# A change to a kernel

A Trainium2 kernel in raw Bass. Each change is traced through the code before it is run; then its result is given, and at the end why.

## The inputs

From the reference program:

~~~python
D_MODEL = 1024
BATCH = 1
SEQ = 128
DEPTH = 2
DEC_BATCH = 1
DEC_SEQ = 256
PAST_LEN = 128
GRID_W = 64
N_EVEN = (DEPTH + 1) // 2
N_ODD = DEPTH // 2
LRU_WIDTH = D_MODEL // 2
LRU_HEADS = 8
LRU_BLOCK = LRU_WIDTH // LRU_HEADS
LRU_C = 8.0
LRU_CONV = 4
SC_WIDTH = D_MODEL // 2
SC_CONV = 3
IN_WIDTH = 2 * LRU_WIDTH + 3 * SC_WIDTH
N_HEADS = 16
HEAD_DIM = D_MODEL // N_HEADS
WIN_R = 8
WIN_C = 16
Q_BLOCK = 128
D_FF = 2816
N_EXPERTS = 8
TOP_K = 2
EPS = 1e-6
NEG_INF = -1e30
kernel_name = "hybrid_diffusion_rglru_shortconv_natten_moe_step"
~~~

The reference program's inputs, by name, type and shape:

~~~text
x_prompt: float32 [1, 128, 1024]
x_sample: float32 [1, 256, 1024]
state_lru: float32 [1, 1, 2, 512]
cache_k: float32 [1, 1, 16, 128, 64]
cache_v: float32 [1, 1, 16, 128, 64]
c: float32 [1, 1024]
c_ctx: float32 [1024]
norm1_g: float32 [2, 1024]
norm2_g: float32 [2, 1024]
w_mod: float32 [2, 1024, 6144]
b_mod: float32 [2, 6144]
w_in: float32 [1, 1024, 2560]
lru_conv_w: float32 [1, 4, 512]
lru_conv_b: float32 [1, 512]
lru_wa: float32 [1, 2, 8, 64, 64]
lru_ba: float32 [1, 2, 512]
lru_wx: float32 [1, 2, 8, 64, 64]
lru_bx: float32 [1, 2, 512]
lru_lam: float32 [1, 2, 512]
sc_conv_w: float32 [1, 3, 512]
sc_conv_b: float32 [1, 512]
w_out: float32 [1, 1024, 1024]
ffn_w_gate: float32 [1, 1024, 2816]
ffn_w_up: float32 [1, 1024, 2816]
ffn_w_down: float32 [1, 2816, 1024]
w_qkv: float32 [1, 1024, 3072]
w_o: float32 [1, 1024, 1024]
rpb: float32 [1, 16, 15, 31]
w_router: float32 [1, 1024, 8]
moe_w_gate: float32 [1, 8, 1024, 2816]
moe_w_up: float32 [1, 8, 1024, 2816]
moe_w_down: float32 [1, 8, 2816, 1024]
final_g: float32 [1024]
~~~

## The kernel

This version passes the check below. Parts that the changes do not touch are left out, as marked.

~~~python
from contextlib import ExitStack
import numpy as np
import concourse.bass as bass
from concourse import mybir
F32 = mybir.dt.float32
F32R = mybir.dt.float32r
I32 = mybir.dt.int32
U32 = mybir.dt.uint32
ALU = mybir.AluOpType
ACT = mybir.ActivationFunctionType
AX_X = mybir.AxisListType.X
P = 128
D = 1024
KC = D // P
T_PROMPT, T_SAMPLE = 128, 256
TILES = (T_PROMPT + T_SAMPLE) // P
GRID_W = 64
HEADS, HD = 16, 64
WIN_C, RPB_R, RPB_C = 16, 15, 31
LRU_W = 512
LC = LRU_W // P
LRU_C = 8.0
D_FF = 2816
SF = 256
WIDTH = [SF] * (D_FF // SF - 1) + [SF // 2] * 2
START = [sum(WIDTH[:j]) for j in range(len(WIDTH))]
STEPS = len(WIDTH)
PIECES = 4
EXPERTS = 8
EPS = 1e-6
NEG = -1e30
GAP = 2
W = T_PROMPT + GAP + T_SAMPLE
S0 = T_PROMPT + GAP
TOK = [0, S0, S0 + P]
SLOT = 6144
SLOTS = 3
UNIT = 2048
SPLIT = 2 * 2 * KC * 2 * SF
COL = {}
def columns():
    at = 0
    for name, n in (("c", 8), ("c_ctx", 8), ("norm1", 16),
                    ("norm2", 16), ("conv_w", 16), ("conv_b", 4), ("ba", 8), ("bx", 8), ("lam", 8),
                    ("sc_w", 12), ("sc_b", 4), ("state", 8)):
        COL[name] = at
        at += n
    return at
N_COLS = columns()
assert N_COLS <= P
MODS = 6 * D
GROUP = 4 * 256
SHIFT_SCALE = 2 * KC
C_ID, C_BEFORE, C_ONES, C_MASK, C_NEG, C_IOTA = 0, 128, 256, 384, 448, 512
C_TOKEN, C_EXP, C_ROW = C_IOTA + 384, C_IOTA + 387, C_IOTA + 395
N_CONST = C_ROW + 8
WORK = 18560
# ... lines 58 to 74 left out
def hybrid_step(nc, consts, x_prompt, x_sample, state_lru, cache_k, cache_v, c, c_ctx, norm1_g, norm2_g,
# ... lines 76 to 80 left out
    with ctx:
        def sb(name, shape, dt=F32):
            return ctx.enter_context(nc.sbuf_tensor(name, shape, dt))
        def sem(name):
            return ctx.enter_context(nc.semaphore(name))
        hn_rows = nc.dram_tensor("hn_rows", (P * TILES, D), F32, kind="Internal").ap()
        mod_rows = nc.dram_tensor("mod_rows", (2, 2 * MODS), F32, kind="Internal").ap()
        y_rows = nc.dram_tensor("y_rows", (EXPERTS * P * TILES + P, D), F32, kind="Internal").ap()
        ring = sb("ring", [P, SLOTS, SLOT])
        mod_extra = sb("mod_extra", [P, UNIT])
        k_sb = sb("k_sb", [P, N_CONST])
        vec_rows = sb("vec_rows", [P, 2, P])
# ... lines 93 to 98 left out
        stats = sb("stats", [P, 8, 4])
# ... lines 100 to 102 left out
        with ExitStack() as first:
            work = first.enter_context(nc.sbuf_tensor("work", [P, WORK], F32))
            xn = first.enter_context(nc.sbuf_tensor("xn", [P, KC * W], F32))
            hn_t = first.enter_context(nc.sbuf_tensor("hn_t", [P, KC, W], F32))
# ... lines 107 to 111 left out
        def at(off, *dims):
            n = int(np.prod(dims))
            v = work[:, off:off + n]
            if len(dims) == 2:
                v = v.rearrange("p (a b) -> p a b", a=dims[0])
            if len(dims) == 3:
                v = v.rearrange("p (a b c) -> p a b c", a=dims[0], b=dims[1])
            return v
        ident = k_sb[:, C_ID:C_ID + P]
        before = k_sb[:, C_BEFORE:C_BEFORE + P]
        ones = k_sb[:, C_ONES:C_ONES + P]
        xn_tok = xn[:, 0:TILES * D].rearrange("p (t d) -> p t d", t=TILES)
        y_t = xn[:, :].rearrange("p (c w) -> p c w", c=KC)
        PW = W + 3
# ... lines 126 to 145 left out
        bias = at(0, HEADS * 6, GRID_W)
        o = HEADS * 6 * GRID_W
        q_t = at(o, KC, W)
        kk_t = at(o + KC * W, KC, W)
        v_tok = at(o + 2 * KC * W, TILES, D)
        o += 2 * KC * W + TILES * D
        kc_t = at(o, KC, P)
        vc = at(o + D, D)
        s_buf = mod_extra[:, 0:768].rearrange("p (a b) -> p a b", a=2)
        p_buf = mod_extra[:, 768:1536].rearrange("p (a b) -> p a b", a=2)
# ... lines 156 to 162 left out
        def step_buffers(off):
            return at(off, SF), at(off + SF, SF), at(off + 2 * SF, 2, P)
# ... lines 165 to 193 left out
        ps = ctx.enter_context(nc.psum_tensor("ps", [P, 8, 512], F32))
        s_const, s_x, s_vec, s_bd, s_cache, s_bias, s_router = (sem("ld_" + n) for n in
            ("const", "x", "vec", "bd", "cache", "bias", "router"))
# ... lines 197 to 207 left out
        mod_copied, mod_bias_in, mod_row_ok, mod_stored, mod_in = (sem("mod_" + n) for n in
            ("copied", "bias_in", "row_ok", "stored", "rows_in"))
        gains_ok = sem("gains_ok")
        ssq_ok, std_ok, xn_ok = sem("ssq_ok"), sem("std_ok"), sem("xn_ok")
        var_ok = sem("var_ok")
        nt_done = sem("norm_turned")
        hn_dve, hn_act = sem("hn_dve"), sem("hn_act")
# ... lines 215 to 222 left out
        out_ps, res_ok = sem("mix_product"), sem("residual_ok")
# ... lines 224 to 229 left out
        qk_ps, qk_ok, v_ps, v_ok = sem("qk_ps"), sem("qk_ok"), sem("v_ps"), sem("v_ok")
# ... lines 231 to 246 left out
        qk_dve, ctx_d, ot_d, ffn_ps = sem("qk_dve_ok"), sem("ctx_dve_ok"), sem("o_t_dve"), sem("ffn_ps")
# ... lines 248 to 250 left out
        F_IN, F_OUT, F_FFN = 0, 5, 7
        F_QKV = F_FFN + STEPS
        F_O = F_QKV + 6
        F_MOE = F_O + 2
        n_dma = [1] * F_FFN + [2] * STEPS + [1] * (F_MOE - F_QKV)
        def slot_of(n):
            return n % SLOTS
        def filled(n):
            return 16 * sum(n_dma[m] for m in range(n + 1) if m % SLOTS == n % SLOTS)
        def frees(n):
            return n == F_OUT or n == F_O
        def last_use(n):
            if frees(n):
                return ring_free[slot_of(n)], sum(frees(m) for m in range(n + 1) if m % SLOTS == n % SLOTS)
            if n < F_OUT:
                return pj, first_item["xcvbg"[n]] + 4
            if F_FFN <= n < F_QKV:
                return lo_ok, PIECES * (n - F_FFN + 1)
            if F_QKV <= n < F_QKV + 4:
                return qk_ps, 4 * (n - F_QKV + 1)
            if F_QKV + 4 <= n < F_O:
                return v_ps, 3 * (n - F_QKV - 3)
            return out_ps, TILES * {F_OUT + 1: 1, F_O + 1: 3}[n]
        TURNS = STEPS // SLOTS
        BASE_FULL = [16 * sum(n_dma[m] for m in range(F_MOE) if m % SLOTS == s) for s in range(SLOTS)]
        def mod_slot(s):
            return mod_extra[:, :] if s == 3 else ring[:, s, 2 * UNIT:3 * UNIT]
        def slab(n):
            return ring[:, slot_of(n), 0:4096].rearrange("p (k f) -> p k f", k=KC)
        def gate_up_raw(s, j):
            return ring[:, s, 0:4096].rearrange("p (g x) -> p g x", g=2)[:, :, 0:KC * WIDTH[j]]\
                .rearrange("p g (k f) -> p g k f", k=KC)
        def down_raw(s, j):
            return ring[:, s, 4096:4096 + WIDTH[j] // P * D].rearrange("p (f d) -> p f d", d=D)
        def split_piece(j, s, part, n):
            k = slice(n * KC // PIECES, (n + 1) * KC // PIECES)
            return (gate_up_raw(s, j)[:, :, k, :],
                    split[:, j % 2, part, k, 0:2 * WIDTH[j]].rearrange("p k (g f) -> p g k f", g=2))
        def cols_of(j):
            return slice(START[j], START[j] + WIDTH[j])
        kview = "(k p) f -> p k f"
        IN_ORDER = [0, 3, 4, 2, 1]
        QKV_ORDER = [2, 3, 0, 1, 4, 5]
        MOD_SPLIT = [(0, 2), (2, 4), (4, 6), (6, 8), (8, 10), (10, 12)]
        items = []
        for g, (kind, eng) in enumerate((("x", "d"), ("c", "a"), ("gate", "a"), ("v", "d"), ("b", "a"), ("g", "a"))):
            for m in range(16 if kind == "gate" else 4):
# ... lines 298 to 300 left out
        for kind, m, eng in items:
# ... lines 302 to 304 left out
        for n, (kind, m, eng) in enumerate(items):
            first_item.setdefault(kind, n)
        PB = 6
        units = [(t, h) for t in (1, 2, 0) for h in range(HEADS)]
        def reverse(v):
            return v.rearrange("p (t q) -> p t q", t=2)[:, :, ::-1]
        def by_tile(v):
            return v.rearrange("p (t q) -> p t q", t=2)
        block = ctx.enter_context(nc.Block())
        @block.sync
        def _(sp):
            def fill(n, dst, src):
                if n >= SLOTS:
                    sp.wait_ge(*last_use(n - SLOTS))
                sp.dma_start(dst, src).then_inc(ring_full[slot_of(n)], 16)
            def mod_group(src, g, first):
                for s in range(4):
                    if not first:
                        sp.wait_ge(mod_used, g * 4 + (s - 3))
                    sp.dma_start(mod_slot(s).rearrange("p (k f) -> p k f", k=KC),
                                 src(s)).then_inc(mod_full[s], 16)
            w0, w1 = (w_mod[l].rearrange(kview, p=P) for l in range(2))
            mod_group(lambda s: w0[:, :, s * 256:(s + 1) * 256], 0, True)
            mod_group(lambda s: w0[:, :, (4 + s) * 256:(5 + s) * 256], 1, False)
            win = w_in[0].rearrange(kview, p=P)
            for f in range(5):
                g = IN_ORDER[f]
                fill(F_IN + f, slab(F_IN + f), win[:, :, g * 512:(g + 1) * 512])
                lo, hi = MOD_SPLIT[f + 1]
                wl, off = (w0, 0) if hi <= 6 else (w1, 6)
                with sp.Fori(lo, hi) as g:
                    mod_group(lambda s: wl[:, :, bass.ds(((g - off) * 4 + s) * 256, 256)], g, False)
# ... lines 337 to 370 left out
            def gate_up_fill(e, j):
                s = slot_of(F_MOE + j)
                for g, wt in enumerate((wge, wue)):
                    sp.dma_start(gate_up_raw(s, j)[:, g], wt[:, bass.ds(e, 1), :, cols_of(j)]
                                 .rearrange("p e k f -> p (e k) f")).then_inc(ring_full[s], 16)
            def down_fill(e, j):
                s = slot_of(F_FFN + j)
                sp.dma_start(down_raw(s, j), wde[:, bass.ds(e, 1), START[j] // P:(START[j] + WIDTH[j]) // P]
                             .rearrange("p e f d -> p (e f) d")).then_inc(down_full[s], 16)
# ... lines 380 to 418 left out
            def ordered(ins):
                n_chain[0] += 1
                ins.then_inc(chain_p, 1)
                pool.wait_ge(chain_p, n_chain[0])
# ... lines 423 to 429 left out
            def load_mod_bias(g):
                pool.dma_start(mod_bias, bias_rows[g * GROUP:(g + 1) * GROUP].partition_broadcast(2))\
                    .then_inc(mod_bias_in, 16)
            def load_mod_rows(a, b, count):
                pool.wait_ge(mod_stored, 16 * count)
                for g in range(2):
                    pool.dma_start(vec_rows[0:b - a, g, :],
                                   mod_rows[g, a * P:b * P].rearrange("(r p) -> r p", p=P)).then_inc(mod_in, 16)
# ... lines 438 to 459 left out
            def gather(k, col):
                table = (idx_a, idx_b)[k]
                pool.tensor_copy(idx_now[:, k:k + 1], table[:, col]).then_inc(idx_ok[k], 1)
            def gather_rows(k):
                pool.indirect_dma_start(
                    out=xg[k], out_offset=None, in_=hn_rows,
                    in_offset=bass.IndirectOffsetOnAxis(ap=idx_now[:, k:k + 1], axis=0),
                ).then_inc(gathered[k], 16)
# ... lines 468 to 488 left out
        def _(act):
            n_chain = [0]
            def ordered(ins):
                n_chain[0] += 1
                ins.then_inc(chain_a, 1)
                act.wait_ge(chain_a, n_chain[0])
# ... lines 495 to 523 left out
            act.activation(cond[:, :, 1], cols[:, COL["c"]:COL["c"] + 8], ACT.Silu).then_inc(cond_ok, 1)
            def mod_out(*groups):
                for g in groups:
                    if g:
                        act.wait_ge(mod_stored, 16 * g)
                    for hf in range(2):
                        act.wait_ge(mod_used, 4 * g + 2 * hf + 2)
                        act.activation(mod_row[:, 512 * hf:512 * hf + 512], ps[0:2, 6 + hf, :],
                                       ACT.Copy).then_inc(mod_copied, 1)
            def squares(n):
                if n == 0:
                    act.wait_ge(s_x, 32)
                else:
                    act.wait_ge(res_ok, n * TILES)
                for t in range(TILES):
                    act.activation(xn_tok[:, t, :], x[:, t, :], ACT.Square,
                                   accum_out=stats[:, n, t:t + 1]).then_inc(ssq_ok, 1)
            def norm(n):
                if n:
                    squares(n)
                act.wait_ge(var_ok, n + 1)
                act.activation(stats[:, n, 0:3], stats[:, n, 0:3], ACT.Sqrt).then_inc(std_ok, 1)
                if n == 4:
                    return
                act.wait_ge(gains_ok, n + 1)
                base = (n // 2) * 48 + (n % 2) * 24
                for ci in range(KC):
                    if ci % 2:
                        act.wait_ge(nt_done, n * KC + ci + 1)
                        for g, (lo, hi, plo) in enumerate(((0, T_PROMPT, 0), (S0, W, P))):
                            ins = act.activation(hn_t[:, ci, lo:hi], ps[:, ci, plo:plo + hi - lo], ACT.Identity,
                                                 bias=modv[:, base + ci, g:g + 1], scale=gains[:, ci, g:g + 1])
                        ins.then_inc(hn_act, 1)
            def gate_in(n):
                at_ = (n // 2) * MODS + (3 * (n % 2) + 2) * D
                if n:
                    act.wait_ge(res_ok, n * TILES)
                else:
                    act.wait_ge(mod_stored, 16 * (2 * MODS // GROUP))
                for g in range(2):
                    act.dma_start(gate_b[:, g, :], mod_rows[g, at_:at_ + D].partition_broadcast(P)).then_inc(gb_ok, 16)
            act.sem_inc(mod_copied, 2)
            squares(0)
            mod_out(0, 1)
            norm(0)
            act.wait_ge(lam_e, 1)
            act.activation(lamz, lamz, ACT.Exp).then_inc(lam_e, 1)
            mods_before = {"c": (2, 3), "gate": (4, 5), "g": (8, 9)}
            for n, (kind, m, eng) in enumerate(items):
                if eng != "a":
                    continue
# ... lines 575 to 591 left out
                if kind == "gate" and m == 15:
                    act.wait_ge(lam_ok, 1)
                    for d in range(2):
                        if d:
                            act.wait_ge(mix_ok, 1)
                        act.wait_ge(ev_a, [v for (s, v), it in zip(ev_n, items) if it[:2] == ("gate", 15)][0])
                        for ch in range(LC):
                            act.activation(dec[:, ch, :], gr[d][:, ch, :], ACT.Exp,
# ... lines 600 to 603 left out
                        ins.then_inc(tanh_ok, 1)
                        act.wait_ge(m_ok, d + 1)
                        act.activation(gr[d], gr[d], ACT.Sqrt).then_inc(root_ok, 1)
                        mod_out(6 + d)
            mod_out(10, 11)
            gate_in(0)
            act.wait_ge(zero_ok, 1)
            busy = [y_rows[(e * TILES + 1) * P:(e + 1) * TILES * P, :] for e in range(EXPERTS)]
# ... lines 612 to 616 left out
            def split_high(j, s):
                for n in range(PIECES):
                    raw, high = split_piece(j, s, 0, n)
                    act.activation(high, raw, ACT.Copy).then_inc(hi_ok, 1)
            def split_high_ffn(j):
                n = F_FFN + j
                act.wait_ge(ring_full[slot_of(n)], filled(n))
                split_high(j, slot_of(n))
            act.wait_ge(y_ok, 1)
            act.wait_ge(st_t, 1)
            split_high_ffn(0)
            split_high_ffn(1)
            norm(1)
            act.wait_ge(nt_done, 2 * KC)
            act.wait_ge(hn_dve, 2 * 4)
            act.wait_ge(hn_act, 2 * 4)
            for t in range(TILES):
                act.activation(hn_hi[:, :, TOK[t]:TOK[t] + P], hn_t[:, :, TOK[t]:TOK[t] + P],
                               ACT.Copy).then_inc(hx_hi, 1)
            gate_in(1)
            def silu(k, j, count, buf):
                act.wait_ge(gu_ready[k], count + 1)
                act.activation(buf[0][:, 0:WIDTH[j]], ps[:, 0, 0:WIDTH[j]], ACT.Silu).then_inc(silu_ok[k], 1)
            for j in range(STEPS):
# ... lines 641 to 646 left out
            for n in range(16):
                if n % 2:
                    act.wait_ge(qk_ps, n + 1)
                    m = n % 8
                    if n < 8:
                        act.activation(kk_t[:, m, :], ps[:, n % 6, 0:W], ACT.Copy).then_inc(qk_ok, 1)
                    else:
                        act.activation(q_t[:, m, 0:P], ps[:, n % 6, 0:P], ACT.Copy, scale=HD ** -0.5)
                        act.activation(by_tile(q_t[:, m, S0:W]), reverse(ps[:, n % 6, S0:W]), ACT.Copy,
                                       scale=HD ** -0.5).then_inc(qk_ok, 1)
            for n in range(6):
                if n % 2:
                    act.wait_ge(v_ps, n + 1)
                    f, t = n // 3, n % 3
                    act.activation(v_tok[:, t, f * 512:(f + 1) * 512], ps[:, n, :], ACT.Copy).then_inc(v_ok, 1)
            act.wait_ge(v_ok, 3)
            act.wait_ge(v_dve_ok, 3)
            act.dma_start(new_v[0, 0].rearrange("h s d -> s h d"),
                          v_tok[:, 0, :].rearrange("p (h d) -> p h d", h=HEADS)).then_inc(st_kv, 16)
            act.wait_ge(kt_ok, 1)
            act.dma_start(new_k[0, 0].rearrange("h s d -> s h d"),
# ... lines 668 to 714 left out
            def turned_in(k, count):
                act.wait_ge(xg_turned[k], count)
                for hf in range(2):
                    ins = act.activation(xg_hi[k][:, 4 * hf:4 * hf + 4, :],
                                         ps[:, 6 + hf, :].rearrange("p (a b) -> p a b", a=4), ACT.Copy)
                ins.then_inc(xgt_a[k], 1)
# ... lines 721 to 731 left out
                def split_ahead(j, of_round):
                    s = slot_of(F_MOE + j)
                    act.wait_ge(ring_full[s], of_round * (32 * TURNS) + (BASE_FULL[s] + 32 * (j // SLOTS + 1)))
                    split_high(j, s)
# ... lines 736 to 777 left out
        def _(dve):
            n_chain = [0]
            def ordered(ins):
                n_chain[0] += 1
                ins.then_inc(chain_d, 1)
                dve.wait_ge(chain_d, n_chain[0])
            def col(name, n):
                return cols[:, COL[name] + n:COL[name] + n + 1]
            def mod_columns(a, b, bank):
                dve.wait_ge(vec_t, 2 if a == 0 else 3)
                dve.tensor_copy(modv[:, a:b, :],
                                ps[:, bank, 0:2 * P].rearrange("p (g m) -> p m g", g=2)[:, 0:b - a, :]).then_inc(mod_ok, 1)
            def set_gains(n):
                base = (n // 2) * 48 + (n % 2) * 24 + 8
                name = ("norm1", "norm2")[n % 2]
                g0 = COL[name] + 8 * (n // 2)
                if n:
                    dve.wait_ge(hn_act, 4 * n)
                dve.scalar_tensor_tensor(out=gains[:, :, :], in0=modv[:, base:base + 8, :], scalar=1.0,
                                         in1=cols[:, g0:g0 + 8].unsqueeze(2).to_broadcast([P, 8, 2]),
                                         op0=ALU.add, op1=ALU.mult).then_inc(gains_ok, 1)
            def norm(n):
                if n < 4:
                    set_gains(n)
                dve.wait_ge(ssq_ok, TILES * (n + 1))
                st = stats[:, n, 0:3]
                dve.tensor_scalar(st, st, 1.0 / D, EPS, ALU.mult, ALU.add).then_inc(var_ok, 1)
                dve.wait_ge(std_ok, n + 1)
                ordered(dve.reciprocal(st, st))
                if n == 4:
                    return
                for t in range(TILES):
                    dve.tensor_scalar(xn_tok[:, t, :], x[:, t, :], stats[:, n, t:t + 1], None, ALU.mult).then_inc(xn_ok, 1)
                base = (n // 2) * 48 + (n % 2) * 24
                dve.wait_ge(gains_ok, n + 1)
                for ci in range(0, KC, 2):
                    dve.wait_ge(nt_done, n * KC + ci + 1)
                    for g, (lo, hi, plo) in enumerate(((0, T_PROMPT, 0), (S0, W, P))):
                        ins = dve.tensor_scalar(hn_t[:, ci, lo:hi], ps[:, ci, plo:plo + hi - lo],
                                                gains[:, ci, g:g + 1], modv[:, base + ci, g:g + 1], ALU.mult, ALU.add)
                    ins.then_inc(hn_dve, 1)
            def residual(n, bank):
                dve.wait_ge(gb_ok, 32 * (n + 1))
                for t in range(TILES):
                    dve.wait_ge(out_ps, n * TILES + t + 1)
                    for hf in range(2):
                        lo, hi = hf * 512, hf * 512 + 512
                        b = ps[:, bank(t, hf), :]
                        dve.tensor_tensor(b, b, gate_b[:, min(t, 1), lo:hi], ALU.mult).then_inc(chain_d, 1)
                        n_chain[0] += 1
                    dve.wait_ge(chain_d, n_chain[0])
                    for hf in range(2):
                        lo, hi = hf * 512, hf * 512 + 512
                        ins = dve.tensor_tensor(x[:, t, lo:hi], x[:, t, lo:hi], ps[:, bank(t, hf), :], ALU.add)
                        if hf == 0:
                            n_chain[0] += 1
                            ins.then_inc(chain_d, 1)
                        else:
                            ins.then_inc(res_ok, 1)
            dve.wait_ge(vec_t, 1)
            dve.tensor_copy(cols[:, 0:N_COLS], ps[:, 0, 0:N_COLS]).then_inc(cols_ok, 1)
            dve.wait_ge(cols_ok, 1)
            lam = cols[:, COL["lam"]:COL["lam"] + 2 * LC]
            ordered(dve.scalar_tensor_tensor(out=lamz, in0=lam, scalar=-1.0, in1=lam, op0=ALU.mult, op1=ALU.min))
            dve.tensor_scalar(lamp, lam, -1.0, 0.0, ALU.mult, ALU.max).then_inc(lam_e, 1)
            mod_columns(0, SHIFT_SCALE, 6)
            dve.wait_ge(mod_ok, 1)
            dve.wait_ge(s_x, 32)
            norm(0)
            dve.wait_ge(lam_e, 2)
# ... lines 848 to 920 left out
            dve.tensor_copy(st_rows[0:8, :], ps[0:8, 7, 0:P]).then_inc(st_r, 1)
            def split_low(j, s, count, pieces):
                for n in pieces:
                    raw, high = split_piece(j, s, 0, n)
                    _, low = split_piece(j, s, 1, n)
                    dve.wait_ge(hi_ok, count + (n + 1))
                    dve.tensor_tensor(low, raw, high.bitcast(F32), ALU.subtract).then_inc(lo_ok, 1)
            def split_low_ffn(j, pieces):
                split_low(j, slot_of(F_FFN + j), PIECES * j, pieces)
            for j in range(2):
                split_low_ffn(j, range(PIECES))
            mod_columns(SHIFT_SCALE, 96, 6)
            residual(0, lambda t, hf: 3 * hf + t)
            dve.wait_ge(mod_ok, 2)
            norm(1)
            dve.wait_ge(nt_done, 2 * KC)
            for t in range(TILES):
                tok = slice(TOK[t], TOK[t] + P)
                dve.wait_ge(hx_hi, t + 1)
                dve.tensor_tensor(hn_lo[:, :, tok], hn_t[:, :, tok], hn_hi[:, :, tok].bitcast(F32),
                                  ALU.subtract).then_inc(hx_lo, 1)
            def hidden(k, j, count, buf):
                w = WIDTH[j]
                dve.wait_ge(silu_ok[k], count + 1)
                dve.tensor_tensor(buf[1][:, 0:w], buf[0][:, 0:w], ps[:, 0, w:2 * w], ALU.mult).then_inc(h_ok[k], 1)
            def hidden_turned(k, j, count, buf):
                w = WIDTH[j]
                dve.wait_ge(h_turned[k], count + 1)
                dve.tensor_copy(buf[2][:, 0:w // P, :], ps[:, 1, 0:w].rearrange("p (f t) -> p f t", t=P))\
                    .then_inc(ht_ok[k], 1)
# ... lines 951 to 956 left out
                    hidden_turned(k, j, j, ffn_buf)
                    if ahead:
                        split_low_ffn(j + 2, range(PIECES // 2, PIECES))
            residual(1, lambda t, hf: 2 + 2 * t + hf)
            norm(2)
            for n in range(0, 16, 2):
                dve.wait_ge(qk_ps, n + 1)
                m = n % 8
                if n < 8:
                    dve.tensor_copy(kk_t[:, m, :], ps[:, n % 6, 0:W]).then_inc(qk_dve, 1)
                else:
                    dve.tensor_scalar(q_t[:, m, 0:P], ps[:, n % 6, 0:P], HD ** -0.5, None, ALU.mult)
                    dve.tensor_scalar(by_tile(q_t[:, m, S0:W]), reverse(ps[:, n % 6, S0:W]), HD ** -0.5, None,
                                      ALU.mult).then_inc(qk_dve, 1)
            dve.wait_ge(kt_ps, 1)
            dve.tensor_copy(k_out, ps[:, 6:8, :].rearrange("p a b -> p (a b)")).then_inc(kt_ok, 1)
            for n in range(0, 6, 2):
                dve.wait_ge(v_ps, n + 1)
                f, t = n // 3, n % 3
                dve.tensor_copy(v_tok[:, t, f * 512:(f + 1) * 512], ps[:, n, :]).then_inc(v_dve_ok, 1)
            dve.wait_ge(ctx_t, 1)
            dve.tensor_copy(kc_t[:, 0:4, :], ps[:, 6, :].rearrange("p (a b) -> p a b", a=4)).then_inc(ctx_d, 1)
            dve.wait_ge(bias_ok, 1)
            for u, (t, h) in enumerate(units):
# ... lines 981 to 1077 left out
            def turned_in(k, count):
                dve.wait_ge(xgt_a[k], count)
                for hf in range(2):
                    c_ = slice(4 * hf, 4 * hf + 4)
                    ins = dve.tensor_tensor(xg_lo[k][:, c_, :], ps[:, 6 + hf, :].rearrange("p (a b) -> p a b", a=4),
                                            xg_hi[k][:, c_, :].bitcast(F32), ALU.subtract)
                ins.then_inc(xgt_d[k], 1)
# ... lines 1085 to 1090 left out
                def split_ahead(j, of_round, pieces):
                    split_low(j, slot_of(F_MOE + j), of_round * (PIECES * STEPS) + PIECES * (STEPS + j), pieces)
# ... lines 1093 to 1124 left out
            for t in range(TILES):
# ... lines 1126 to 1129 left out
                ordered(dve.tensor_tensor(a, a, gate_b[:, min(t, 1), :], ALU.mult))
                dve.tensor_tensor(x[:, t, :], x[:, t, :], a, ALU.add).then_inc(res_ok, 1)
            dve.wait_ge(res_ok, 4 * TILES)
            norm(4)
            dve.wait_ge(s_fin, 16)
# ... lines 1135 to 1138 left out
        def _(pe):
            def turn(dst, src):
                return pe.transpose(dst, src, ident[0:src.shape[0], 0:src.shape[0]])
            def norm(n):
                pe.wait_ge(xn_ok, TILES * (n + 1))
                for ci in range(KC):
                    for t in range(TILES):
                        ins = turn(ps[:, ci, t * P:(t + 1) * P], xn_tok[:, t, ci * P:(ci + 1) * P])
                    ins.then_inc(nt_done, 1)
            def hn_ready(n):
                pe.wait_ge(hn_dve, 4 * (n + 1))
                pe.wait_ge(hn_act, 4 * (n + 1))
            def mod_groups(lo, hi):
                with pe.Fori(lo, hi) as g:
                    for s in range(4):
                        if s % 2 == 0:
                            pe.wait_ge(mod_copied, g * 2 + (s // 2 + 1))
                        pe.wait_ge(mod_full[s], g * 16 + 16)
                        wt = mod_slot(s).rearrange("p (k f) -> p k f", k=KC)
                        for k in range(KC):
                            ins = pe.matmul(ps[0:2, 6 + s // 2, (s % 2) * 256:(s % 2 + 1) * 256], cond[:, k, :],
                                            wt[:, k, :], start=(k == 0), stop=(k == KC - 1))
                        ins.then_inc(mod_used, 1)
            def turn_mod_rows(n_rows, count):
                pe.wait_ge(mod_in, count)
                for g in range(2):
                    ins = turn(ps[:, 6, g * P:g * P + n_rows], vec_rows[0:n_rows, g, :])
                ins.then_inc(vec_t, 1)
            def full(n):
                pe.wait_ge(ring_full[slot_of(n)], filled(n))
            pe.wait_ge(s_const, 16)
            pe.wait_ge(s_vec, 16 * 12)
            turn(ps[:, 0, 0:N_COLS], vec_rows[0:N_COLS, 0, :]).then_inc(vec_t, 1)
            pe.wait_ge(cond_ok, 2)
            mod_groups(0, 2)
            turn_mod_rows(SHIFT_SCALE, 32)
            pe.wait_ge(mod_ok, 1)
            norm(0)
            hn_ready(0)
            pe.wait_ge(gap_ok, 3)
            fill_n = {"x": 0, "c": 1, "v": 2, "b": 3, "g": 4}
            after = {"x": (2, 4), "c": (4, 6), "v": (6, 8), "b": (8, 10), "g": (10, 12)}
            for n, (kind, m, eng) in enumerate(items):
                if n >= PB:
                    pe.wait_ge(*ev_n[n - PB])
                if kind == "gate":
                    if n == first_item["gate"]:
                        pe.wait_ge(s_bd, 16 * 8)
                    pe.wait_ge(xc_ok, m % 4 + 1)
                    pe.matmul(ps[:, n % PB, 0:W], bd[:, m, :], xc[:, m % 4, :], start=True, stop=True).then_inc(pj, 1)
                    continue
                f = fill_n[kind]
# ... lines 1191 to 1194 left out
                                    start=(k == 0), stop=(k == KC - 1))
                ins.then_inc(pj, 1)
                if m == 3:
                    mod_groups(*after[kind])
            def product(n_sub, base_fill, lhs, bank):
                for f in range(2):
                    n = base_fill + f
                    full(n)
                    for t in range(TILES):
                        for k in range(KC):
                            ins = pe.matmul(ps[:, bank(t, f), :], lhs[:, k, TOK[t]:TOK[t] + P], slab(n)[:, k, :],
                                            start=(k == 0), stop=(k == KC - 1))
                        if f == 1:
                            ins.then_inc(out_ps, 1)
                    if f == 0:
                        ins.then_inc(ring_free[slot_of(n)], 1)
                        if n == F_OUT:
                            turn_mod_rows(96 - SHIFT_SCALE, 64)
            pe.wait_ge(ev_a, ev_n[-1][1])
            pe.wait_ge(st_ok, 2)
            pe.wait_ge(mod_copied, 2 + 2 * (2 * MODS // GROUP))
            turn(ps[0:8, 7, 0:P], st8).then_inc(st_t, 1)
            pe.wait_ge(y_ok, 1)
            product(0, F_OUT, y_t, lambda t, f: 3 * f + t)
            def gate_up(j, hi, lo, k):
                w = WIDTH[j]
                for c_ in range(KC):
                    for n, (xt, part) in enumerate(((hi, 0), (hi, 1), (lo, 0))):
                        ins = pe.matmul(ps[:, 0, 0:2 * w], xt(c_), split[:, j % 2, part, c_, 0:2 * w],
                                        start=(c_ == 0 and n == 0), stop=(c_ == KC - 1 and n == 2))
                ins.then_inc(gu_ready[k], 1)
            def turn_hidden(k, j, count, buf):
                pe.wait_ge(h_ok[k], count + 1)
                for f in range(WIDTH[j] // P):
                    ins = turn(ps[:, 1, f * P:(f + 1) * P], buf[1][:, f * P:(f + 1) * P])
                ins.then_inc(h_turned[k], 1)
            def down(s, j, k, count, buf):
                pe.wait_ge(ht_ok[k], count + 1)
                last = WIDTH[j] // P - 1
                for f in range(last + 1):
                    for hf in range(2):
                        ins = pe.matmul(ps[:, 2 + 2 * k + hf, :], buf[2][:, f, :],
                                        down_raw(s, j)[:, f, hf * 512:(hf + 1) * 512],
                                        start=(j == 0 and f == 0), stop=(j == STEPS - 1 and f == last))
                return ins
# ... lines 1240 to 1299 left out
            for u in range(n_units + 2):
                if u < n_units:
# ... lines 1302 to 1304 left out
                        pe.wait_ge(s_ok, 2 * (u - 1))
                    q = q_t[r:r + 64, ci, TOK[t]:TOK[t] + P]
                    if t:
                        pe.matmul(ps[:, u % 2, 0:256], q, kk_t[r:r + 64, ci, S0:W], start=True, stop=True)
                        ins = pe.matmul(ps[:, u % 2, 256:384], q, kc_t[r:r + 64, ci, :], start=True, stop=True)
                    else:
                        ins = pe.matmul(ps[:, u % 2, 0:P], q, kk_t[r:r + 64, ci, 0:P], start=True, stop=True)
                    ins.then_inc(sc_ps, 1)
# ... lines 1313 to 1376 left out
            def turn_gathered(k, count):
                pe.wait_ge(gathered[k], count)
                for c_ in range(KC):
                    ins = turn(ps[:, 6 + c_ // 4, (c_ % 4) * P:(c_ % 4 + 1) * P], xg[k][:, c_ * P:(c_ + 1) * P])
                ins.then_inc(xg_turned[k], 1)
# ... lines 1382 to 1424 left out
_INS = ['x_prompt', 'x_sample', 'state_lru', 'cache_k', 'cache_v', 'c', 'c_ctx', 'norm1_g', 'norm2_g', 'w_mod', 'b_mod',
# ... lines 1426 to 1428 left out
_OUTS = [(1, 128, 1024), (1, 256, 1024), (1, 1, 2, 512), (1, 1, 16, 128, 64), (1, 1, 16, 128, 64)]
def kernel(**inputs):
# ... lines 1431 to 1434 left out
    args = [nc.dram_tensor("shape_constants_dram", (P, N_CONST), F32, kind="ExternalInput").ap()]
    for name in _INS:
        a = np.ascontiguousarray(inputs[name])
        arrays[f"in_{name}_dram"] = a
        args.append(nc.dram_tensor(f"in_{name}_dram", a.shape, mybir.dt.from_np(a.dtype), kind="ExternalInput").ap())
    for i, shape in enumerate(_OUTS):
        args.append(nc.dram_tensor(f"out_{i}_dram", shape, F32, kind="ExternalOutput").ap())
# ... lines 1442 to 1445 left out
~~~

## The check

Each version is built for the chip and then run in the instruction-level simulator with its race detector on. The run must end, and the outputs must be finite and agree with the reference within bounds. A version can fail by a data race, a semaphore race, a deadlock, NaN or inf, wrong values, a read of memory that it has not written, or a refusal by the build. The simulator fills memory that was never written with NaN and refuses most reads of bytes that still belong to an earlier tile.

## Change 1, to the kernel above

~~~diff
--- before.py
+++ after.py
@@ -146,10 +146,10 @@
         bias = at(0, HEADS * 6, GRID_W)
         o = HEADS * 6 * GRID_W
         q_t = at(o, KC, W)
-        kk_t = at(o + KC * W, KC, W)
-        v_tok = at(o + 2 * KC * W, TILES, D)
+        kk_t = at(o + KC * W, KC, W + P)
+        kc_t = kk_t[:, :, W:W + P]
+        v_tok = at(o + 2 * KC * W + D, TILES, D)
         o += 2 * KC * W + TILES * D
-        kc_t = at(o, KC, P)
         vc = at(o + D, D)
         s_buf = mod_extra[:, 0:768].rearrange("p (a b) -> p a b", a=2)
         p_buf = mod_extra[:, 768:1536].rearrange("p (a b) -> p a b", a=2)
@@ -208,7 +208,8 @@
         mod_copied, mod_bias_in, mod_row_ok, mod_stored, mod_in = (sem("mod_" + n) for n in
             ("copied", "bias_in", "row_ok", "stored", "rows_in"))
         gains_ok = sem("gains_ok")
-        ssq_ok, std_ok, xn_ok = sem("ssq_ok"), sem("std_ok"), sem("xn_ok")
+        ssq_ok, std_ok, rms_ok = sem("ssq_ok"), sem("std_ok"), sem("rms_ok")
+        xn_ok, xn_act = sem("xn_ok"), sem("xn_act_ok")
         var_ok = sem("var_ok")
         nt_done = sem("norm_turned")
         hn_dve, hn_act = sem("hn_dve"), sem("hn_act")
@@ -291,7 +292,7 @@
         kview = "(k p) f -> p k f"
         IN_ORDER = [0, 3, 4, 2, 1]
         QKV_ORDER = [2, 3, 0, 1, 4, 5]
-        MOD_SPLIT = [(0, 2), (2, 4), (4, 6), (6, 8), (8, 10), (10, 12)]
+        MOD_SPLIT = {"x": (4, 6), "c": (6, 8), "v": (8, 10), "b": (10, 12), "g": ()}
         items = []
         for g, (kind, eng) in enumerate((("x", "d"), ("c", "a"), ("gate", "a"), ("v", "d"), ("b", "a"), ("g", "a"))):
             for m in range(16 if kind == "gate" else 4):
@@ -325,12 +326,15 @@
                                  src(s)).then_inc(mod_full[s], 16)
             w0, w1 = (w_mod[l].rearrange(kview, p=P) for l in range(2))
             mod_group(lambda s: w0[:, :, s * 256:(s + 1) * 256], 0, True)
-            mod_group(lambda s: w0[:, :, (4 + s) * 256:(5 + s) * 256], 1, False)
+            with sp.Fori(1, 4) as g:
+                mod_group(lambda s: w0[:, :, bass.ds((g * 4 + s) * 256, 256)], g, False)
             win = w_in[0].rearrange(kview, p=P)
             for f in range(5):
                 g = IN_ORDER[f]
                 fill(F_IN + f, slab(F_IN + f), win[:, :, g * 512:(g + 1) * 512])
-                lo, hi = MOD_SPLIT[f + 1]
+                if not MOD_SPLIT["xcvbg"[f]]:
+                    continue
+                lo, hi = MOD_SPLIT["xcvbg"[f]]
                 wl, off = (w0, 0) if hi <= 6 else (w1, 6)
                 with sp.Fori(lo, hi) as g:
                     mod_group(lambda s: wl[:, :, bass.ds(((g - off) * 4 + s) * 256, 256)], g, False)
@@ -531,12 +535,18 @@
                         act.activation(mod_row[:, 512 * hf:512 * hf + 512], ps[0:2, 6 + hf, :],
                                        ACT.Copy).then_inc(mod_copied, 1)
             def squares(n):
-                if n == 0:
-                    act.wait_ge(s_x, 32)
-                else:
-                    act.wait_ge(res_ok, n * TILES)
                 for t in range(TILES):
-                    act.activation(xn_tok[:, t, :], x[:, t, :], ACT.Square,
+                    if n == 0:
+                        act.wait_ge(s_x, 32)
+                    else:
+                        act.wait_ge(res_ok, (n - 1) * TILES + t + 1)
+                    if n in (0, 4):
+                        dropped = xn_tok[:, t, :]
+                    else:
+                        dropped = mod_extra[:, (t % 2) * D:(t % 2 + 1) * D]
+                        if t == 2:
+                            act.wait_ge(ssq_ok, TILES * n + 1)
+                    act.activation(dropped, x[:, t, :], ACT.Square,
                                    accum_out=stats[:, n, t:t + 1]).then_inc(ssq_ok, 1)
             def norm(n):
                 if n:
@@ -545,6 +555,10 @@
                 act.activation(stats[:, n, 0:3], stats[:, n, 0:3], ACT.Sqrt).then_inc(std_ok, 1)
                 if n == 4:
                     return
+                act.wait_ge(rms_ok, n + 1)
+                act.activation(xn_tok[:, 1, :], x[:, 1, :], ACT.Copy, scale=stats[:, n, 1:2]).then_inc(xn_act, 1)
+                if n == 0:
+                    mod_out(3)
                 act.wait_ge(gains_ok, n + 1)
                 base = (n // 2) * 48 + (n % 2) * 24
                 for ci in range(KC):
@@ -564,11 +578,11 @@
                     act.dma_start(gate_b[:, g, :], mod_rows[g, at_:at_ + D].partition_broadcast(P)).then_inc(gb_ok, 16)
             act.sem_inc(mod_copied, 2)
             squares(0)
-            mod_out(0, 1)
+            mod_out(0, 1, 2)
             norm(0)
             act.wait_ge(lam_e, 1)
             act.activation(lamz, lamz, ACT.Exp).then_inc(lam_e, 1)
-            mods_before = {"c": (2, 3), "gate": (4, 5), "g": (8, 9)}
+            mods_before = {"c": (4, 5), "gate": (6, 7), "g": (10, 11)}
             for n, (kind, m, eng) in enumerate(items):
                 if eng != "a":
                     continue
@@ -604,8 +618,7 @@
                         ins.then_inc(tanh_ok, 1)
                         act.wait_ge(m_ok, d + 1)
                         act.activation(gr[d], gr[d], ACT.Sqrt).then_inc(root_ok, 1)
-                        mod_out(6 + d)
-            mod_out(10, 11)
+                        mod_out(8 + d)
             gate_in(0)
             act.wait_ge(zero_ok, 1)
             busy = [y_rows[(e * TILES + 1) * P:(e + 1) * TILES * P, :] for e in range(EXPERTS)]
@@ -625,7 +638,6 @@
             act.wait_ge(y_ok, 1)
             act.wait_ge(st_t, 1)
             split_high_ffn(0)
-            split_high_ffn(1)
             norm(1)
             act.wait_ge(nt_done, 2 * KC)
             act.wait_ge(hn_dve, 2 * 4)
@@ -633,6 +645,7 @@
             for t in range(TILES):
                 act.activation(hn_hi[:, :, TOK[t]:TOK[t] + P], hn_t[:, :, TOK[t]:TOK[t] + P],
                                ACT.Copy).then_inc(hx_hi, 1)
+            split_high_ffn(1)
             gate_in(1)
             def silu(k, j, count, buf):
                 act.wait_ge(gu_ready[k], count + 1)
@@ -649,7 +662,7 @@
                     act.wait_ge(qk_ps, n + 1)
                     m = n % 8
                     if n < 8:
-                        act.activation(kk_t[:, m, :], ps[:, n % 6, 0:W], ACT.Copy).then_inc(qk_ok, 1)
+                        act.activation(kk_t[:, m, 0:W], ps[:, n % 6, 0:W], ACT.Copy).then_inc(qk_ok, 1)
                     else:
                         act.activation(q_t[:, m, 0:P], ps[:, n % 6, 0:P], ACT.Copy, scale=HD ** -0.5)
                         act.activation(by_tile(q_t[:, m, S0:W]), reverse(ps[:, n % 6, S0:W]), ACT.Copy,
@@ -803,10 +816,11 @@
                 st = stats[:, n, 0:3]
                 dve.tensor_scalar(st, st, 1.0 / D, EPS, ALU.mult, ALU.add).then_inc(var_ok, 1)
                 dve.wait_ge(std_ok, n + 1)
-                ordered(dve.reciprocal(st, st))
+                dve.reciprocal(st, st).then_inc(rms_ok, 1)
+                dve.wait_ge(rms_ok, n + 1)
                 if n == 4:
                     return
-                for t in range(TILES):
+                for t in (0, 2):
                     dve.tensor_scalar(xn_tok[:, t, :], x[:, t, :], stats[:, n, t:t + 1], None, ALU.mult).then_inc(xn_ok, 1)
                 base = (n // 2) * 48 + (n % 2) * 24
                 dve.wait_ge(gains_ok, n + 1)
@@ -816,9 +830,9 @@
                         ins = dve.tensor_scalar(hn_t[:, ci, lo:hi], ps[:, ci, plo:plo + hi - lo],
                                                 gains[:, ci, g:g + 1], modv[:, base + ci, g:g + 1], ALU.mult, ALU.add)
                     ins.then_inc(hn_dve, 1)
-            def residual(n, bank):
+            def residual(n, bank, tiles=range(TILES)):
                 dve.wait_ge(gb_ok, 32 * (n + 1))
-                for t in range(TILES):
+                for t in tiles:
                     dve.wait_ge(out_ps, n * TILES + t + 1)
                     for hf in range(2):
                         lo, hi = hf * 512, hf * 512 + 512
@@ -840,7 +854,7 @@
             lam = cols[:, COL["lam"]:COL["lam"] + 2 * LC]
             ordered(dve.scalar_tensor_tensor(out=lamz, in0=lam, scalar=-1.0, in1=lam, op0=ALU.mult, op1=ALU.min))
             dve.tensor_scalar(lamp, lam, -1.0, 0.0, ALU.mult, ALU.max).then_inc(lam_e, 1)
-            mod_columns(0, SHIFT_SCALE, 6)
+            mod_columns(0, SHIFT_SCALE, 0)
             dve.wait_ge(mod_ok, 1)
             dve.wait_ge(s_x, 32)
             norm(0)
@@ -927,8 +941,7 @@
                     dve.tensor_tensor(low, raw, high.bitcast(F32), ALU.subtract).then_inc(lo_ok, 1)
             def split_low_ffn(j, pieces):
                 split_low(j, slot_of(F_FFN + j), PIECES * j, pieces)
-            for j in range(2):
-                split_low_ffn(j, range(PIECES))
+            split_low_ffn(0, range(PIECES))
             mod_columns(SHIFT_SCALE, 96, 6)
             residual(0, lambda t, hf: 3 * hf + t)
             dve.wait_ge(mod_ok, 2)
@@ -939,6 +952,7 @@
                 dve.wait_ge(hx_hi, t + 1)
                 dve.tensor_tensor(hn_lo[:, :, tok], hn_t[:, :, tok], hn_hi[:, :, tok].bitcast(F32),
                                   ALU.subtract).then_inc(hx_lo, 1)
+            split_low_ffn(1, range(PIECES))
             def hidden(k, j, count, buf):
                 w = WIDTH[j]
                 dve.wait_ge(silu_ok[k], count + 1)
@@ -957,13 +971,15 @@
                     hidden_turned(k, j, j, ffn_buf)
                     if ahead:
                         split_low_ffn(j + 2, range(PIECES // 2, PIECES))
-            residual(1, lambda t, hf: 2 + 2 * t + hf)
+                    if j == STEPS - 1 and k:
+                        residual(1, lambda t, hf: 2 + 2 * t + hf, (k - 1,))
+            residual(1, lambda t, hf: 2 + 2 * t + hf, (TILES - 1,))
             norm(2)
             for n in range(0, 16, 2):
                 dve.wait_ge(qk_ps, n + 1)
                 m = n % 8
                 if n < 8:
-                    dve.tensor_copy(kk_t[:, m, :], ps[:, n % 6, 0:W]).then_inc(qk_dve, 1)
+                    dve.tensor_copy(kk_t[:, m, 0:W], ps[:, n % 6, 0:W]).then_inc(qk_dve, 1)
                 else:
                     dve.tensor_scalar(q_t[:, m, 0:P], ps[:, n % 6, 0:P], HD ** -0.5, None, ALU.mult)
                     dve.tensor_scalar(by_tile(q_t[:, m, S0:W]), reverse(ps[:, n % 6, S0:W]), HD ** -0.5, None,
@@ -1140,11 +1156,15 @@
             def turn(dst, src):
                 return pe.transpose(dst, src, ident[0:src.shape[0], 0:src.shape[0]])
             def norm(n):
-                pe.wait_ge(xn_ok, TILES * (n + 1))
-                for ci in range(KC):
-                    for t in range(TILES):
+                for t in range(TILES):
+                    if t == 1:
+                        pe.wait_ge(xn_act, n + 1)
+                    else:
+                        pe.wait_ge(xn_ok, 2 * n + 1 + t // 2)
+                    for ci in range(KC):
                         ins = turn(ps[:, ci, t * P:(t + 1) * P], xn_tok[:, t, ci * P:(ci + 1) * P])
-                    ins.then_inc(nt_done, 1)
+                        if t == TILES - 1:
+                            ins.then_inc(nt_done, 1)
             def hn_ready(n):
                 pe.wait_ge(hn_dve, 4 * (n + 1))
                 pe.wait_ge(hn_act, 4 * (n + 1))
@@ -1159,10 +1179,10 @@
                             ins = pe.matmul(ps[0:2, 6 + s // 2, (s % 2) * 256:(s % 2 + 1) * 256], cond[:, k, :],
                                             wt[:, k, :], start=(k == 0), stop=(k == KC - 1))
                         ins.then_inc(mod_used, 1)
-            def turn_mod_rows(n_rows, count):
+            def turn_mod_rows(n_rows, count, bank):
                 pe.wait_ge(mod_in, count)
                 for g in range(2):
-                    ins = turn(ps[:, 6, g * P:g * P + n_rows], vec_rows[0:n_rows, g, :])
+                    ins = turn(ps[:, bank, g * P:g * P + n_rows], vec_rows[0:n_rows, g, :])
                 ins.then_inc(vec_t, 1)
             def full(n):
                 pe.wait_ge(ring_full[slot_of(n)], filled(n))
@@ -1170,14 +1190,15 @@
             pe.wait_ge(s_vec, 16 * 12)
             turn(ps[:, 0, 0:N_COLS], vec_rows[0:N_COLS, 0, :]).then_inc(vec_t, 1)
             pe.wait_ge(cond_ok, 2)
-            mod_groups(0, 2)
-            turn_mod_rows(SHIFT_SCALE, 32)
+            mod_groups(0, 3)
+            turn_mod_rows(SHIFT_SCALE, 32, 0)
+            mod_groups(3, 4)
+            pe.wait_ge(mod_copied, 2 + 2 * 4)
             pe.wait_ge(mod_ok, 1)
             norm(0)
             hn_ready(0)
             pe.wait_ge(gap_ok, 3)
             fill_n = {"x": 0, "c": 1, "v": 2, "b": 3, "g": 4}
-            after = {"x": (2, 4), "c": (4, 6), "v": (6, 8), "b": (8, 10), "g": (10, 12)}
             for n, (kind, m, eng) in enumerate(items):
                 if n >= PB:
                     pe.wait_ge(*ev_n[n - PB])
@@ -1195,7 +1216,8 @@
                                     start=(k == 0), stop=(k == KC - 1))
                 ins.then_inc(pj, 1)
                 if m == 3:
-                    mod_groups(*after[kind])
+                    if MOD_SPLIT[kind]:
+                        mod_groups(*MOD_SPLIT[kind])
             def product(n_sub, base_fill, lhs, bank):
                 for f in range(2):
                     n = base_fill + f
@@ -1209,7 +1231,7 @@
                     if f == 0:
                         ins.then_inc(ring_free[slot_of(n)], 1)
                         if n == F_OUT:
-                            turn_mod_rows(96 - SHIFT_SCALE, 64)
+                            turn_mod_rows(96 - SHIFT_SCALE, 64, 6)
             pe.wait_ge(ev_a, ev_n[-1][1])
             pe.wait_ge(st_ok, 2)
             pe.wait_ge(mod_copied, 2 + 2 * (2 * MODS // GROUP))
@@ -1305,8 +1327,7 @@
                         pe.wait_ge(s_ok, 2 * (u - 1))
                     q = q_t[r:r + 64, ci, TOK[t]:TOK[t] + P]
                     if t:
-                        pe.matmul(ps[:, u % 2, 0:256], q, kk_t[r:r + 64, ci, S0:W], start=True, stop=True)
-                        ins = pe.matmul(ps[:, u % 2, 256:384], q, kc_t[r:r + 64, ci, :], start=True, stop=True)
+                        ins = pe.matmul(ps[:, u % 2, 0:384], q, kk_t[r:r + 64, ci, S0:W + P], start=True, stop=True)
                     else:
                         ins = pe.matmul(ps[:, u % 2, 0:P], q, kk_t[r:r + 64, ci, 0:P], start=True, stop=True)
                     ins.then_inc(sc_ps, 1)
~~~

### Trace

1. The diff, in order.
 - Layout: `kk_t` grows to `KC x (W + P)`, `kc_t` becomes `kk_t[:, :, W:W + P]`, `v_tok` moves up by `D`.
 - Semaphores: `rms_ok` and `xn_act` are added.
 - `MOD_SPLIT` becomes a dict keyed by kind; SP loads mod groups 1 to 3 before `w_in`.
 - ACT `squares`: waits per tile, scratch in `mod_extra` for n = 1, 2, 3.
 - ACT `norm`: scales tile 1 into `xn_tok`, with `mod_out(3)` inside norm(0).
 - ACT mod order shifts by two groups; `split_high_ffn(1)` moves after `hx_hi`.
 - kk_t evictions on ACT and DVE take `0:W`.
 - DVE: `rms_ok` replaces `ordered`; tiles 0 and 2 only; `residual` gets a tile list; `mod_columns` reads bank 0; `split_low_ffn(1)` moves; residual(1) is spread over the last FFN step.
 - PE: `norm` loops tile-outer, `mod_groups(0, 3)` and `(3, 4)` come first, `turn_mod_rows` takes a bank, two score matmuls become one.

2. Layout. KC*W = 8*386 = 3088. `kk_t` holds 8*514 = 4112 words, from o+3088 to o+7200. `v_tok` starts at o+6176+1024 = o+7200 and ends at o+10272. `vc` is at (o+9248)+1024 = o+10272, as before. With o = 6144 the end is 17440, below WORK = 18560. `o` itself keeps its value for the unprinted lines. No overlap.

3. Score matmul. `kk_t[r:r + 64, ci, S0:W + P]` is columns 130 to 514, so 384 columns: 256 own keys, then 128 context keys, in the old order. The output of 384 fp32 fits one bank. Are the context keys written before this read? The old pair of matmuls had nothing between them, so the waits in front covered `kc_t` too. Printed writers use the names `kc_t[:, 0:4, :]` and `kk_t[:, m, 0:W]`, which are disjoint. The gap columns 128 and 129 are not read. Closed.

4. Mod groups, start. There are 12288/1024 = 12 groups. SP waits `mod_used >= 4g+s-3`: g=1,s=0 gives 1; g=3,s=3 gives 12, the same slot's previous use. PE needs `mod_copied >= 2g+1+hf`; ACT starts it at 2.
 PE group 2 needs 5 and 6, which is 2 plus groups 0 and 1. Group 3 needs 7 and 8, met by `mod_out(0, 1, 2)`. ACT's `mod_out(3)` comes after `rms_ok`. That needs DVE past `mod_columns`, hence `vec_t` 2, hence PE's turn, which sits before `mod_groups(3, 4)`. PE's `mod_copied >= 10` comes after issuing group 3. The printed part has no cycle.
 `mod_out(3)` also needs `mod_stored >= 48`, so Pool must store group 2 before norm(0) ends. Pool's group loop is left out and is not guessed at.

5. Bank 0 for the first turn. Does PE overwrite the `cols` transpose before DVE has read it? DVE's copy gives `cols_ok`, ACT's Silu reads `cols` and gives `cond_ok`, and PE waits `cond_ok` 2 before any mod group. Then PE's norm(0) overwrites bank 0 only after `mod_ok` 1, that is after `mod_columns` read it. Banks 6 and 7 are covered by `mod_copied` 10. Meanwhile group 3 writes banks 6 and 7 while DVE reads bank 0, so there is no bank conflict.

6. Mod groups, middle and end. PE runs 4,5 after x; 6,7 after c; 8,9 after v; 10,11 after b. ACT takes 4,5 at c; 6,7 at gate; 8+d at gate 15; 10,11 at g. At gate 15 ACT waits `mod_used` 34, which needs the v products. In the printed item order these are 24 to 27 and wait for evictions 18 to 21, already done. SP: x (4,6) uses w0 with off 0, c (6,8) uses w1 with off 6, b reaches 12, g skips. Last ACT value: 4*11+4 = 48. `mod_copied` ends at 26, which is PE's wait before the state turn. Counts agree.

7. `squares` scratch. For n=1, tiles 0, 1, 2 write halves 0, 1, 0 of `mod_extra`; tile 2 waits `ssq_ok >= 4`, which is tile 0's increment. Is slot 3 still being read by a mod matmul? ACT has passed `mod_used` 48. For n=2 the earlier scratch writes are closed by `var_ok` from norm(1). For n=3, `s_buf` and `p_buf` have been consumed before `out_ps` and `res_ok` of attention. DVE's first `s_buf` write follows `ssq_ok` 9. The source of the zero fill of `y_rows` is in left-out lines and cannot be checked against `mod_extra`.

8. Why the scratch moved matters: ACT now starts a square on `res_ok (n-1)*3+t+1` while PE may still read `y_t` in `xn` for later tiles. Scratch in `mod_extra` avoids that. `xn_tok[:, 1, :]` is written only after `rms_ok`, which follows all three squares and so all three residuals and products. For n=4 the scratch is `xn_tok` and the wait is per tile (10, 11, 12). Does the expert sum's buffer `a` share those bytes? Its definition is left out; this stays open.

9. `norm` on DVE, ACT and PE. `xn_ok` gains 2 per norm; PE waits 2n+1 for tile 0 and 2n+2 for tile 2, `xn_act` n+1 for tile 1. n=3: 7, 4, 8. `nt_done` rises once per ci, in tile 2's pass, to 8(n+1), as the consumers expect. Bank ci is complete at its increment, and PE then writes only later banks, so readers and writer stay apart.
 Are all eight banks free at tile 0? `xn_ok` follows residual reads on DVE and, through `rms_ok` and `ssq_ok`, ACT's work. Before norm(1), `mod_ok` 2 is waited for, closing bank 6. Free.
 `ACT.Copy` with a `[P, 1]` SBUF scale: the Trainium skill's ScalarE page gives scale as an immediate or a per-partition pointer. `stats` is read after `rms_ok`. Legal and ordered.

10. Removing `ordered` around the reciprocal: `chain_d` is counted by `n_chain` at the increments, so dropping one pair keeps it consistent. DVE still waits `rms_ok` before using `st`; by the Vector page the per-op DRAIN does not make a same-engine read after a write safe.

11. Split moves. ACT order: split 0, norm(1), `hx_hi`, split 1, `gate_in(1)`. DVE order: low 0, residual(0), norm(1), `hx_lo`, low 1. `hi_ok` runs 4 then 8, `lo_ok` likewise; the order over j is unchanged. ACT waits on nothing DVE does after `hx_lo` before split 1. No cycle.

12. Residual(1) spread. At j = last, k=1 handles tile 0 (`out_ps` 4), k=2 tile 1 (5), then tile 2 (6). Could PE need hidden(2) before tile 0's `down`? `down` for tile 0 needs `ht_ok[0]`, which is done; DVE stands after `hidden_turned(1)`. Only a `down(0)` placed behind turn 2 would block. PE's FFN loop is left out, so that order is not shown. Banks 2+2t+hf are separate from banks 0 and 1 and from the later tiles' `down` banks, where PE continues. `gb_ok` 64 comes from `gate_in(1)`, ahead of ACT's FFN loop.

13. Weighing. Every printed count, bank and address closes. The riskiest new access is the early `mod_extra` scratch at norm(1), closed against the mod matmuls by `act.wait_ge(mod_used, 4 * g + 2 * hf + 2)` at 48 and between tiles by `act.wait_ge(ssq_ok, TILES * n + 1)`. What remains are unseen lines: Pool's group order and PE's FFN order (a hang), and the n=4 scratch or zero source (a race). A pass is the forecast.

Verdict before the run: it passes the check (chance of passing: 70 in 100).

### Result

The version passed the check.

## Why change 1 passed

A near version failed with a data race:

~~~text
RaceCondition: Single-core race (core 0)
WRITE(xn) without proper synchronization with prior op READ(xn) which is PE instruction #623, but this WRITE is only synchronized with PE instructions through #622.
Prior Instruction I-4651 :  PE Matmult out=[dt.float32@ps_set+2048:[[4096, 128], [1, 512]]] in=[dt.float32@ring_set:[[18432, 128], [1, 512]], dt.float32@xn_set+130:[[3088, 128], [1, 128]]] start_tensor_calc=True stop_tensor_calc=False tile_size=(128, 128) tile_position=(0, 0) 
[cut]
~~~

From that version to this one:

~~~diff
--- before.py
+++ after.py
@@ -541,5 +541,11 @@
                     else:
                         act.wait_ge(res_ok, (n - 1) * TILES + t + 1)
-                    act.activation(xn_tok[:, t, :], x[:, t, :], ACT.Square,
+                    if n in (0, 4):
+                        dropped = xn_tok[:, t, :]
+                    else:
+                        dropped = mod_extra[:, (t % 2) * D:(t % 2 + 1) * D]
+                        if t == 2:
+                            act.wait_ge(ssq_ok, TILES * n + 1)
+                    act.activation(dropped, x[:, t, :], ACT.Square,
                                    accum_out=stats[:, n, t:t + 1]).then_inc(ssq_ok, 1)
             def norm(n):
~~~

The change lets ACT square a tile as soon as that tile's residual is added: `act.wait_ge(res_ok, (n - 1) * TILES + t + 1)`. At norm(1), `res_ok` 1 follows `out_ps` 1, which covers PE only through tile 0 of `product(0, F_OUT, y_t, ...)`. PE may still read `y_t`, which is a view of `xn`, for tiles 1 and 2.

The line that keeps this right is `dropped = mod_extra[:, (t % 2) * D:(t % 2 + 1) * D]`, which sends the unwanted squares elsewhere. ACT has by then passed `mod_used` 48, so no mod matmul still reads `mod_extra`, and `ssq_ok` 4 orders the reuse of half 0.

The near version wrote `xn_tok[:, t, :]` at every n. Its message fits: the stationary operand `xn_set+130` is `y_t` chunk 0 at `TOK[1]` = 130, and `ps_set+2048` is bank 4 = 3*1+1, so this is tile 1, f = 1, k = 0. PE was ordered only through #622, likely tile 0's last matmul. The printed part of the message does not name the writing instruction; the lines that differ change where the Square writes, so it is a Square, likely tile 0's.

The kernel before the change was protected by `act.wait_ge(res_ok, n * TILES)`. The later normalised writes into `xn_tok` still wait for all three squares, through `rms_ok`. The deciding rule, that a write must be ordered after the earlier read, comes from the message and the code.

On a chip. No chip run of this version is shown, and a pass in the simulator leaves that open.

The trace in hindsight. The forecast was right. Step 8 decided it: it names the early Square, PE's remaining reads of `y_t` in `xn`, and the scratch in `mod_extra` that avoids them; step 7 clears that scratch. The recounted values hold: `vc` at o+10272, `mod_used` 48, `mod_copied` 26, `ssq_ok` 4, `xn_ok` 7 and 8.

Steps 4, 7, 8 and 12 left doubts on unprinted lines: Pool's stores, the zero source, the n = 4 scratch and PE's FFN order. Step 6 also takes the item order from partly left-out lines. The pass settles these for the simulator run only.

To carry over. When a wait for all tiles becomes a wait per tile, check every buffer the early instruction writes, discarded outputs included, for views that another engine still reads for the later tiles.
